# A change to a kernel

A Trainium2 kernel in Tile for eight cores. Each change is traced through the code before it is run; then its result is given, and at the end why.

## The inputs

From the reference program:

~~~python
D_MODEL = 2048
BATCH = 1
SEQ = 256
DEPTH = 1
SB_HEADS = 8
SB_HEAD_DIM = 128
SB_WIDTH = SB_HEADS * SB_HEAD_DIM
Q_BLOCK = 128
S5_WIDTH = 1024
S5_GROUP = 16
S5_GROUPS = S5_WIDTH // S5_GROUP
S5_STATE = 64
ML_HEADS = 4
ML_HEAD_DIM = 256
ML_WIDTH = ML_HEADS * ML_HEAD_DIM
ML_CHUNK = 64
ML_CONV = 4
N_GROUPS = 4
EXPERTS_PER_GROUP = 8
N_EXPERTS = N_GROUPS * EXPERTS_PER_GROUP
TOP_K = 2
EXPERT_FF = 256
EPS = 1e-6
IN_SIZES = (SB_WIDTH, SB_WIDTH, SB_WIDTH,
            S5_WIDTH,
            ML_WIDTH, ML_WIDTH, ML_WIDTH, ML_WIDTH,
            ML_HEADS, ML_HEADS,
            D_MODEL, D_MODEL, D_MODEL)
IN_COLS = sum(IN_SIZES)
kernel_name = "hybrid_sb_s5_mlstm_hmoe_adaln"
~~~

The reference program's inputs, by name, type and shape, before any split over the cores:

~~~text
x: bfloat16 [1, 256, 2048]
c: bfloat16 [1, 2048]
norm_mix_g: bfloat16 [1, 2048]
norm_moe_g: bfloat16 [1, 2048]
final_g: bfloat16 [2048]
w_ada: bfloat16 [1, 2048, 12288]
b_ada: bfloat16 [1, 12288]
w_in: bfloat16 [1, 2048, 14344]
ml_conv: bfloat16 [1, 4, 2048]
ml_i_bias: bfloat16 [1, 4]
ml_f_bias: bfloat16 [1, 4]
s5_lam_re: bfloat16 [1, 64, 64]
s5_lam_im: bfloat16 [1, 64, 64]
s5_log_dt: bfloat16 [1, 64]
s5_b_re: bfloat16 [1, 64, 64, 16]
s5_b_im: bfloat16 [1, 64, 64, 16]
s5_c_re: bfloat16 [1, 64, 16, 64]
s5_c_im: bfloat16 [1, 64, 16, 64]
s5_d: bfloat16 [1, 1024]
s5_w_glu: bfloat16 [1, 1024, 1024]
p_sb: bfloat16 [1, 1024, 2048]
p_s5: bfloat16 [1, 1024, 2048]
p_ml: bfloat16 [1, 1024, 2048]
w_out: bfloat16 [1, 2048, 2048]
moe_w_group: bfloat16 [1, 2048, 4]
moe_b_group: bfloat16 [1, 4]
moe_w_router: bfloat16 [1, 2048, 32]
moe_b_router: bfloat16 [1, 32]
moe_w1: bfloat16 [1, 32, 2048, 256]
moe_w3: bfloat16 [1, 32, 2048, 256]
moe_w2: bfloat16 [1, 32, 256, 2048]
~~~

## The kernel

This version passes the check below. Parts that the changes do not touch are left out, as marked.

~~~python
import numpy as np
import ml_dtypes
from concourse import mybir
import concourse.bass as bass
BF = mybir.dt.bfloat16
F32 = mybir.dt.float32
F16 = mybir.dt.float16
ACT = mybir.ActivationFunctionType
OP = mybir.AluOpType
AX = mybir.AxisListType
MAGIC = 12582912.0
TWO_PI = 6.283185307179586
D = 2048
EPS = 1e-6
CAP = 32
DBG = None
C8 = ("core_a", "core_b", "hbm")
GROUPS = [list(range(8))]
O_Q, O_K, O_V, O_U = 0, 1024, 2048, 3072
O_MQ, O_MK, O_MV, O_MO = 4096, 5120, 6144, 7168
O_IF, O_G = 8192, 8200
def input_shard_spec():
# ... lines 23 to 44 left out
def kernel(tc, ins, outs):
    nc = tc.nc
    out = outs[0]
    V, S, P, T = nc.vector, nc.scalar, nc.gpsimd, nc.tensor
    SYNC = mybir.DependencyInfo(mybir.DependencyClass.Sync, mybir.DependencyReason.DATA)
    pid = nc.partition_id()
    head = pid // 2
    sel_np = np.zeros((4, 8, 2, 128), np.float32)
# ... lines 53 to 55 left out
    sel_dram = nc.inline_tensor(sel_np.reshape(32, 256), name="selhead")
# ... lines 57 to 72 left out
    DEPTH = 3
    def wload(dst, src, eng=None):
        d = (eng or nc.sync).dma_start(out=dst, in_=src)
        if len(bulk) >= DEPTH:
            tc.add_manual_dep(d.ins, bulk[-DEPTH].ins.name, SYNC, reason="throttle")
        for g in gates:
            tc.add_manual_dep(d.ins, g.ins.name, SYNC, reason="gate")
        gates.clear()
        bulk.append(d)
        return d
    import contextlib
    es = contextlib.ExitStack()
    with es:
        es.enter_context(tc.manual_schedule())
        cpool = es.enter_context(tc.sbuf_pool(name="const", bufs=1))
        wpool = es.enter_context(tc.sbuf_pool(name="w", bufs=10))
        psum = es.enter_context(tc.psum_pool(name="ps", bufs=8))
        es_early = contextlib.ExitStack()
        epool = es_early.enter_context(tc.sbuf_pool(name="early", bufs=1))
        def ps(shape=(128, 512), dt=F32, name="ps"):
            return psum.tile(list(shape), dt, name=name, tag="ps")
        def wunit(name):
            return wpool.tile([128, 16, 256], BF, name=name, tag="w8")
        ones_bf = cpool.tile([128, 256], BF, name="ones_bf")
        P.memset(ones_bf[:], 1.0)
        blob = cpool.tile([128, 1192], BF, name="blob")
        id_bf, cmask, ustr, negm = blob[:, 0:128], blob[:, 128:512], blob[:, 512:640], blob[:, 768:1152]
        mC, mB = blob[:, 1152:1160], blob[:, 1160:1192].rearrange("p (a b) -> p a b", a=4)
        neg_half = cpool.tile([128, 4], F32, name="neg_half")
        P.memset(neg_half[:], -0.5)
        vB = cpool.tile([64, 128], BF, name="vB")
        P.memset(vB[:], 0.0)
        ones_f = cpool.tile([128, 256], F32, name="ones_f")
        P.memset(ones_f[:], 1.0)
        id_f = cpool.tile([128, 128], F32, name="id_f")
        P.affine_select(out=id_f[:], in_=ones_f[:, 0:128], pattern=[[-1, 128]], compare_op=OP.is_equal, fill=0.0, base=0, channel_multiplier=1)
        iot = epool.tile([128, 256], F32, name="iot")
        P.iota(iot[:], pattern=[[1, 256]], base=0, channel_multiplier=0, allow_small_or_imprecise_dtypes=True)
        xq = epool.tile([128, 4, 260], F16, name="xq")
        P.memset(xq[:, :, 0:4], 0.0)
        cst = cpool.tile([16, 128], BF, name="cst")
# ... lines 114 to 116 left out
        vA = cpool.tile([24, 128], BF, name="vA")
        nc.scalar.dma_start(out=vA[0:16, :], in_=ins["norm_mix_g"][0, :].rearrange("(k q) -> k q", q=128))
        nc.scalar.dma_start(out=vA[16:24, :], in_=bada[0:4, bass.ds(pid * 2, 2), :])
        xs_ = epool.tile([128, 2, D], BF, name="x", tag="A8")
        for tt in range(2):
# ... lines 122 to 130 left out
        mc = ins["ml_conv"][0].rearrange("j (s r q) -> s j r q", s=2, q=128)
        ldt = cpool.tile([4, 2], BF, name="ldt")
        nc.gpsimd.dma_start(out=ldt[:], in_=ins["s5_log_dt"][0, :].rearrange("(i g) -> i g", g=2))
        for s in range(2):
            nc.gpsimd.dma_start(out=vB[32 + s * 8:40 + s * 8, :], in_=mc[s][:, bass.ds(head * 2, 2), :])
        bnat = [cpool.tile([128, 4, 16], BF, name="bre"), cpool.tile([128, 4, 16], BF, name="bim")]
        cnat = [cpool.tile([128, 64], BF, name="cre"), cpool.tile([128, 64], BF, name="cim")]
        for t_, k_ in zip(bnat, ("s5_b_re", "s5_b_im")):
            nc.gpsimd.dma_start(out=t_[:], in_=ins[k_][0].rearrange("(i g) p h -> (g p) i h", g=2))
        for t_, k_ in zip(cnat, ("s5_c_re", "s5_c_im")):
            nc.gpsimd.dma_start(out=t_[:], in_=ins[k_][0].rearrange("g h p -> (g h) p"))
        ifb = cpool.tile([8, 1], BF, name="ifb")
        nc.gpsimd.dma_start(out=ifb[0:4, :], in_=ins["ml_i_bias"][0, :].rearrange("(a b) -> a b", b=1))
        nc.gpsimd.dma_start(out=ifb[4:8, :], in_=ins["ml_f_bias"][0, :].rearrange("(a b) -> a b", b=1))
        sel = cpool.tile([8, 2, 128], F32, name="sel")
        nc.gpsimd.dma_start(out=sel[:].rearrange("a b c -> a (b c)"), in_=sel_dram[bass.ds(head * 8, 8), :])
        ss1 = cpool.tile([128, 2], F32, name="ss1")
        xnT = cpool.tile([128, 16, 256], F16, name="xnT", tag="X8")
        S.activation(xnT[:, 0:8, :].rearrange("p a b -> p (a b)"), xs_[:, 0, :], ACT.Square, accum_out=ss1[:, 0:1])
        V.scalar_tensor_tensor(xnT[:, 8:16, :].rearrange("p a b -> p (a b)"), xs_[:, 1, :], 1.0, xs_[:, 1, :], OP.mult, OP.mult, accum_out=ss1[:, 1:2])
        id_h = cpool.tile([128, 128], F16, name="id_h")
# ... lines 152 to 154 left out
        cact = cpool.tile([128, 16], F16, name="cact")
        S.activation(cact[:], cps[:, 0:16], ACT.Silu)
        T.transpose(cps[:, 64:88], vA[:], id_bf[0:24, 0:24])
        vecA = cpool.tile([128, 24], F32, name="vecA")
        V.tensor_copy(vecA[:], cps[:, 64:88])
        e1o = cpool.tile([128, 8, 4], F32, name="e1o")
        e2o = cpool.tile([128, 8, 256], F16, name="e2o", tag="E2O")
        y_2 = cpool.tile([128, 2, 8, 256], F16, name="y_2", tag="YA")
        y_sb, y_s5 = y_2[:, 0], y_2[:, 1]
        y_ml = cpool.tile([128, 8, 256], F16, name="y_ml")
        cc1 = es.enter_context(contextlib.ExitStack())
        cc = cc1.enter_context(tc.collective(replica_groups=GROUPS, shared_outs=[e1o[:], e2o[:], y_2[:], y_ml[:]], sems=5))
        sm = list(cc.sems)
        def gather(dst, src, sem, pat="R p f -> S p R f"):
            inc = cc.remote_dma_broadcast_einops(dst, src, remote_sem=sem, repeat=pat)
            cc.wait_inc(sem, inc, acquire=[dst])
        rs1 = cpool.tile([128, 2], F32, name="rs1")
        xn16 = cpool.tile([128, 2, D], F16, name="xn16", tag="T8")
        V.tensor_scalar(rs1[:], ss1[:], 1.0 / D, EPS, OP.mult, OP.add)
        P.tensor_tensor(rs1[:], rs1[:], neg_half[:, 0:2], OP.pow)
        for tt in range(2):
            V.tensor_scalar(xn16[:, tt, :], xs_[:, tt, :], rs1[:, tt:tt + 1], None, OP.mult)
        eps1 = ps(name="eps1")
        def matvec(s):
            for j in range(2):
                for k in range(16):
                    T.matmul(eps1[:, s * 2 + j:s * 2 + j + 1], lhsT=a1[s][:, k, j * 128:(j + 1) * 128], rhs=cact[:, k:k + 1], start=(k == 0), stop=(k == 15))
        matvec(0)
        def xtr(kq):
            xp = ps((128, 1024), F16, "xp")
            for k4 in range(4):
                k = kq * 4 + k4
                for tt in range(2):
                    T.transpose(xp[:, k4 * 256 + tt * 128:k4 * 256 + tt * 128 + 128], xn16[:, tt, k * 128:(k + 1) * 128], id_h[:])
            if kq % 2 == 0:
                V.tensor_copy(xnT[:, kq * 4:kq * 4 + 4, :].rearrange("p a b -> p (a b)"), xp[:])
            else:
                S.copy(xnT[:, kq * 4:kq * 4 + 4, :].rearrange("p a b -> p (a b)"), xp[:])
# ... lines 193 to 195 left out
        vecB = cpool.tile([128, 64], F32, name="vecB")
        V.tensor_copy(vecB[:], vps[:, 0:64])
        dtr = cpool.tile([4, 2, 64], F32, name="dtr")
# ... lines 199 to 201 left out
        dts = cpool.tile([128, 4], F32, name="dts")
        S.activation(dts[:], dps[:, 0:4], ACT.Exp)
        sv = cpool.tile([128, 24, 4], F32, name="sv")
        def c4(i):
            return sv[:, i, :]
        lre, lim = vecB[:, 1:5], vecB[:, 5:9]
# ... lines 208 to 213 left out
        S.activation(c4(TA), c4(A_), ACT.Tanh, scale=0.5)
        S.activation(c4(SH), c4(PH), ACT.Sin, scale=TWO_PI / 2)
        S.activation(c4(SB_), c4(PH), ACT.Sin, scale=TWO_PI)
        xtr(1)
        matvec(1)
        e1i = cpool.tile([128, 4], F32, name="e1i")
# ... lines 220 to 243 left out
        ltri = cpool.tile([128, 128], F32, name="ltri")
        S.copy(ltri[:], blob[:, 640:768])
        dgc = epool.tile([128, 16, 128], BF, name="dgc", tag="A4")
        for s in range(2):
            for j in range(4):
                for r in range(2):
                    P.tensor_scalar(dgc[:, (s * 2 + r) * 4 + j, :], id_bf, vecB[:, 32 + s * 8 + j * 2 + r:33 + s * 8 + j * 2 + r], None, OP.mult)
        win = ins["w_in"][0].rearrange("(k p) c -> p k c", p=128)
        def wl128(t, half, off):
            wload(t[:, :, half * 128:half * 128 + 128], win[:, :, bass.ds(pid * 128 + off, 128)])
        def wl256(t, off, idx):
            wload(t[:], win[:, :, bass.ds(idx * 256 + off, 256)])
        w_uv = wunit("w_uv")
        w_mq, w_mk, w_qk, w_vo = wunit("w_mq"), wunit("w_mk"), wunit("w_qk"), wunit("w_vo")
        w_g = [wunit(f"w_g{b}") for b in range(3)]
        wif = cpool.tile([128, 16, 8], BF, name="wif")
        for hh in range(2):
            wload(w_uv[:, hh * 8:hh * 8 + 8, 0:128], win[:, hh * 8:hh * 8 + 8, bass.ds(pid * 128 + O_U, 128)])
        gates.append(e1_ready)
        wl128(w_qk, 0, O_Q)
        wl128(w_qk, 1, O_K)
        wload(wif[:], win[:, :, O_IF:O_IF + 8])
        wl256(w_mq, O_MQ, head)
        wl256(w_mk, O_MK, head)
        wl128(w_vo, 0, O_V)
        wl128(w_uv, 1, O_MV)
        wl128(w_vo, 1, O_MO)
        wl256(w_g[0], O_G, pid)
        wglu = epool.tile([128, 8, 128], BF, name="wglu")
# ... lines 273 to 275 left out
        wpa = cpool.tile([128, 2, 8, 256], BF, name="wpa", tag="WA")
        wpm = cpool.tile([128, 8, 256], BF, name="wpm")
        wp = [wpa[:, 0], wpa[:, 1], wpm[:]]
        for nm, t_ in (("p_sb", wp[0]), ("p_s5", wp[1]), ("p_ml", wp[2])):
            wload(t_, ins[nm][0].rearrange("(r p) c -> p r c", p=128))
        a2 = {}
        def wlada(q):
            a2[q] = wunit(f"ada{q}")
            for hh in range(2):
                wload(a2[q][:, hh * 8:hh * 8 + 8, :], wada[q][:, hh * 8:hh * 8 + 8, bass.ds(pid * 256, 256)])
        wlada(3)
        wo = wunit("wo")
        for hh in range(2):
# ... lines 289 to 292 left out
        bg = cpool.tile([128, 3, 256], F32, name="bg")
        bgb = cpool.tile([128, 3, 256], BF, name="bgb")
# ... lines 295 to 297 left out
        gng = cpool.tile([128, 256], BF, name="gng")
        nc.gpsimd.dma_start(out=gng[:], in_=ins["norm_moe_g"][0, :].partition_broadcast(128))
        gfin = cpool.tile([128, 256], BF, name="gfin")
        nc.gpsimd.dma_start(out=gfin[:], in_=ins["final_g"][:].partition_broadcast(128))
        brt = cpool.tile([128, 36], BF, name="brt")
        nc.gpsimd.dma_start(out=brt[:, 0:4], in_=ins["moe_b_group"][0, :].partition_broadcast(128))
        nc.gpsimd.dma_start(out=brt[:, 4:36], in_=ins["moe_b_router"][0, :].partition_broadcast(128))
        wrb = cpool.tile([128, 2, 36], BF, name="wrb")
        nc.gpsimd.dma_start(out=wrb[:, :, 0:4], in_=ins["moe_w_group"][0].rearrange("(j p) e -> p j e", p=128))
        nc.gpsimd.dma_start(out=wrb[:, :, 4:36], in_=ins["moe_w_router"][0].rearrange("(j p) e -> p j e", p=128))
        xsl = cpool.tile([128, 2, 256], BF, name="xsl")
        nc.gpsimd.dma_start(out=xsl[:], in_=ins["x"][0].rearrange("(t p) c -> p t c", p=128)[:, :, bass.ds(pid * 256, 256)])
        Asc = cpool.tile([128, 16], F32, name="Asc")
        Ash = cpool.tile([128, 16], F32, name="Ash")
        V.scalar_tensor_tensor(Asc[:].rearrange("p (r j) -> p r j", j=2), e1o[:, :, 2:4], 1.0, vecA[:, 0:16].rearrange("p (r j) -> p r j", j=2), OP.add, OP.mult)
        V.tensor_copy(Ash[:].rearrange("p (r j) -> p r j", j=2), e1o[:, :, 0:2])
        hT = epool.tile([128, 16, 256], F16, name="hT", tag="A8")
        for k in range(16):
            if k % 3 == 2:
                S.activation(hT[:, k, :], xnT[:, k, :], ACT.Identity, bias=Ash[:, k:k + 1], scale=Asc[:, k:k + 1])
            else:
                V.tensor_scalar(hT[:, k, :], xnT[:, k, :], Asc[:, k:k + 1], Ash[:, k:k + 1], OP.mult, OP.add)
        def projT(dst, w):
            for k in range(16):
                T.matmul(dst, lhsT=w(k), rhs=hT[:, k, :], start=(k == 0), stop=(k == 15))
        ups = ps(name="ups")
        projT(ups[:, 0:256], lambda k: w_uv[:, k, 0:128])
        uT = epool.tile([128, 256], F16, name="uT")
        S.copy(uT[:], ups[:, 0:256])
        angrnd = cpool.tile([128, 2, 4, 256], F32, name="angrnd", tag="T8")
        ang, rnd = angrnd[:, 0], angrnd[:, 1]
        cosT = epool.tile([128, 4, 256], F16, name="cosT")
        sinT = epool.tile([128, 4, 256], F16, name="sinT")
# ... lines 331 to 334 left out
        S.activation(ang, rnd, ACT.Sin, scale=TWO_PI / 2)
        S.activation(ang, ang, ACT.Square, scale=2.0 ** 0.5)
        qkp = ps(name="qkp")
        projT(qkp[:, 0:256], lambda k: w_qk[:, k, 0:128])
        projT(qkp[:, 256:512], lambda k: w_qk[:, k, 128:256])
        ifp = ps(name="ifp")
        projT(ifp[0:8, 0:256], lambda k: wif[:, k, :])
        ifs = cpool.tile([8, 256], F32, name="ifs")
        ifb_f = cpool.tile([8, 1], F32, name="ifb_f")
        V.tensor_copy(ifb_f[:], ifb[:])
        V.tensor_scalar(ifs[:], ifp[0:8, 0:256], ifb_f[:], None, OP.add)
        def mproj(s, w):
            mp = ps(name="mp")
            for r in range(2):
                projT(mp[:, r * 256:(r + 1) * 256], lambda k: w[:, k, r * 128:(r + 1) * 128])
            S.copy(xq[:, s * 2:s * 2 + 2, 4:260], mp[:].rearrange("p (a b) -> p a b", a=2))
        V.tensor_scalar(cosT[:], ang, -1.0, 1.0, OP.mult, OP.add)
        bb = cpool.tile([128, 2, 4, 16], F32, name="bb")
        btmp = cpool.tile([128, 4, 16], F32, name="btmp")
        def bc(i):
            return c4(i).unsqueeze(2).to_broadcast([128, 4, 16])
        V.tensor_tensor(bb[:, 0], bnat[0][:], bc(CR), OP.mult)
# ... lines 357 to 361 left out
        bexp = epool.tile([128, 2, 4, 8, 16], BF, name="bexp", tag="D2")
        for ri in range(2):
            V.tensor_tensor(bexp[:, ri], bb[:, ri].unsqueeze(2).to_broadcast([128, 4, 8, 16]), mB.unsqueeze(3).to_broadcast([128, 4, 8, 16]), OP.mult)
        cexp = epool.tile([128, 2, 8, 64], BF, name="cexp", tag="E2")
        for ri in range(2):
            V.tensor_tensor(cexp[:, ri], cnat[ri][:].unsqueeze(1).to_broadcast([128, 8, 64]), mC.unsqueeze(2).to_broadcast([128, 8, 64]), OP.mult)
        mproj(0, w_mq)
        Bm = epool.tile([128, 2, 4, 128], BF, name="Bm")
        bps = ps((128, 1024), BF, "bps")
        for ri in range(2):
# ... lines 372 to 375 left out
        Cm = epool.tile([128, 3, 4, 128], BF, name="Cm")
        cps2 = ps((128, 1024), BF, "cps2")
        for ri in range(2):
# ... lines 379 to 386 left out
        dgD = cpool.tile([128, 128], BF, name="dgD")
        V.tensor_scalar(dgD[:], id_bf, vecB[:, 0:1], None, OP.mult)
        qksb = epool.tile([128, 2, 256], F16, name="qksb")
        S.copy(qksb[:].rearrange("p a b -> p (a b)"), qkp[:])
        bu = [epool.tile([128, 4, 256], F16, name="bur"), epool.tile([128, 4, 256], F16, name="bui")]
        for ri in range(2):
            for h2 in range(2):
                bp = ps(name="bp")
                for q in range(2):
                    T.matmul(bp[:, q * 256:(q + 1) * 256], lhsT=Bm[:, ri, h2 * 2 + q, :], rhs=uT[:], start=True, stop=True)
                S.copy(bu[ri][:, h2 * 2:h2 * 2 + 2, :].rearrange("p a b -> p (a b)"), bp[:])
        zps = ps(name="zps")
        T.matmul(zps[:, 0:256], lhsT=qksb[:, 1, 0:128], rhs=qksb[:, 0, :], start=True, stop=True)
        T.matmul(zps[:, 256:384], lhsT=qksb[:, 1, 128:256], rhs=qksb[:, 0, 128:256], start=True, stop=True)
        zm = epool.tile([128, 384], F32, name="zm")
        V.scalar_tensor_tensor(zm[:], zps[:, 0:384], 128.0 ** -0.5, negm, OP.mult, OP.add)
        sp = epool.tile([128, 384], F32, name="sp")
        V.scalar_tensor_tensor(sp[:], zm[:], -1.0, zm[:], OP.mult, OP.min)
        S.activation(sp[:], sp[:], ACT.Exp)
        t03 = cpool.tile([128, 4, 4, 256], F16, name="s5t", tag="T8")
# ... lines 407 to 416 left out
        lf = epool.tile([128, 256], F32, name="lf")
        le = epool.tile([128, 256], F32, name="le")
        fpre = epool.tile([128, 256], F32, name="fpre")
# ... lines 420 to 426 left out
        mproj(1, w_mk)
        zr = epool.tile([128, 4, 256], F16, name="zr", tag="D2")
        zi = epool.tile([128, 4, 256], F16, name="zi", tag="E2")
# ... lines 430 to 433 left out
        vps3 = ps(name="vps3")
        vsb = epool.tile([128, 2, 128], F16, name="vsb")
        for tt in range(2):
            for k in range(16):
                T.matmul(vps3[:, tt * 128:(tt + 1) * 128], lhsT=hT[:, k, tt * 128:(tt + 1) * 128], rhs=w_vo[:, k, 0:128], start=(k == 0), stop=(k == 15))
        S.copy(vsb[:].rearrange("p a b -> p (a b)"), vps3[:, 0:256])
# ... lines 440 to 449 left out
        wsb = epool.tile([128, 384], F16, name="wsb")
        S.activation(wsb[:], zm[:], ACT.Exp)
        qkT = epool.tile([128, 4, 256], F16, name="qkT")
        for s in range(2):
            cp = ps(name="cp")
            for r in range(2):
                for j in range(4):
                    T.matmul(cp[:, r * 256:(r + 1) * 256], lhsT=dgc[:, (s * 2 + r) * 4 + j, :], rhs=xq[:, s * 2 + r, 1 + j:257 + j], start=(j == 0), stop=(j == 3))
            S.activation(qkT[:, s * 2:s * 2 + 2, :].rearrange("p a b -> p (a b)"), cp[:], ACT.Silu)
        vps2 = ps(name="vps2")
        vml = epool.tile([128, 2, 128], F16, name="vml")
        for tt in range(2):
            for k in range(16):
                T.matmul(vps2[:, tt * 128:(tt + 1) * 128], lhsT=hT[:, k, tt * 128:(tt + 1) * 128], rhs=w_uv[:, k, 128:256], start=(k == 0), stop=(k == 15))
        S.copy(vml[:].rearrange("p a b -> p (a b)"), vps2[:, 0:256])
        yps = ps(name="yps")
        T.matmul(yps[:, 0:256], lhsT=dgD[:], rhs=uT[:], start=True, stop=False)
# ... lines 467 to 469 left out
        yg = cpool.tile([128, 256], F16, name="yg")
        S.activation(yg[:], yps[:, 0:256], ACT.Gelu_apprx_tanh)
        gather(e2o[:], yg[:], sm[1])
        ops_ = ps(name="ops_")
        projT(ops_[:, 0:256], lambda k: w_vo[:, k, 128:256])
        th = epool.tile([128, 256], F32, name="th")
        S.activation(th[:], ops_[:, 0:256], ACT.Tanh, scale=0.5)
        Bc = epool.tile([128, 256], F32, name="Bc")
        V.tensor_tensor_scan(Bc[:], ones_f[:], lf[:], 0.0, OP.mult, OP.add)
        aa = epool.tile([128, 256], F32, name="aa")
        V.tensor_tensor(aa[:], ib[:, 0:256], Bc[:], OP.subtract)
        Mx = epool.tile([128, 256], F32, name="Mx")
        V.tensor_tensor_scan(Mx[:], aa[:], aa[:], 0.0, OP.max, OP.max)
        en = epool.tile([128, 256], F32, name="en")
        V.tensor_tensor(en[:], Bc[:], Mx[:], OP.add)
        S.activation(en[:], en[:], ACT.Exp, scale=-1.0)
        ap_ = cpool.tile([128, 2], F32, name="ap_")
        jnk = epool.tile([128, 128], F32, name="jnk")
        for b in range(2):
            V.scalar_tensor_tensor(jnk[:], aa[:, b * 128:(b + 1) * 128], 1.0, id_f[:], OP.mult, OP.mult, accum_out=ap_[:, b:b + 1])
        dT = epool.tile([128, 384], F32, name="dT")
        V.tensor_scalar(dT[:, 0:256], Mx[:], ap_[:, 0:1], 0.0, OP.subtract, OP.max)
        V.tensor_scalar(dT[:, 256:384], Mx[:, 128:256], ap_[:, 1:2], 0.0, OP.subtract, OP.max)
        dTb = epool.tile([128, 384], F16, name="dTb")
# ... lines 494 to 500 left out
        wml = epool.tile([128, 384], F16, name="wml")
# ... lines 502 to 505 left out
        yso = cpool.tile([128, 256], F16, name="yso")
        V.tensor_copy(yso[:], ysp[:, 0:256])
        gather(y_sb, yso[:], sm[3])
        gth = cpool.tile([128, 3, 512], F16, name="gth")
        def gate(b):
            gp = ps(name="gp")
            for r in range(2):
                projT(gp[:, r * 256:(r + 1) * 256], lambda k: w_g[b][:, k, r * 128:(r + 1) * 128])
            S.activation(gth[:, b, :], gp[:], ACT.Tanh, scale=0.5)
        gate(0)
# ... lines 516 to 524 left out
        th2 = epool.tile([128, 256], F32, name="th2")
        S.activation(th2[:], gps[:, 0:256], ACT.Tanh, scale=0.5)
        V.tensor_scalar(th2[:], th2[:], 0.5, 0.5, OP.mult, OP.add)
        y5o = cpool.tile([128, 256], F16, name="y5o")
# ... lines 529 to 536 left out
        ymo = cpool.tile([128, 256], F16, name="ymo")
        V.tensor_tensor(ymo[:], ndp[:, 0:256], en[:], OP.mult)
        gather(y_ml[:], ymo[:], sm[2])
        gate(2)
        def adavec(i, w):
            ap2 = ps(name="ap2")
            for k in range(16):
                T.matmul(ap2[:, 0:256], lhsT=cbc[:, k, :], rhs=w[:, k, :], start=(k == 0), stop=(k == 15))
            V.tensor_tensor(bg[:, i, :], ap2[:, 0:256], bgb[:, i, :], OP.add)
# ... lines 546 to 549 left out
        sh2l = cpool.tile([128, 2], F32, name="sh2l")
        V.tensor_tensor(sh2l[:], sh2p[:, 0:2], vecA[:, 22:24], OP.add)
        es_early.close()
        lpool = es.enter_context(tc.sbuf_pool(name="late", bufs=1, reuse_waits="tile"))
        iosl = lpool.tile([128, CAP], F32, name="iosl")
        P.iota(iosl[:], pattern=[[1, CAP]], base=0, channel_multiplier=0, allow_small_or_imprecise_dtypes=True)
        cc1.close()
        e4t = cpool.tile([128, 2, 8, 256], F16, name="e4o", tag="X8")
        e4o = [e4t[:, 0], e4t[:, 1]]
        e4s = cpool.tile([128, 8, 2], F32, name="e4s")
        e5b = cpool.tile([128, 8, 512], F16, name="e5b", tag="T8")
        e5a = cpool.tile([128, 8, 110], F32, name="e5a", tag="E2O")
        cc2 = contextlib.ExitStack()
        cc = cc2.enter_context(tc.collective(replica_groups=GROUPS, shared_outs=[e4t[:], e4s[:], e5a[:], e5b[:]], sems=5))
        sm = list(cc.sems)
        def gather(dst, src, sem, pat="R p f -> S p R f"):
            inc = cc.remote_dma_broadcast_einops(dst, src, remote_sem=sem, repeat=pat)
            cc.wait_inc(sem, inc, acquire=[dst])
        cbc = lpool.tile([128, 16, 128], F16, name="cbc")
        S.copy(cbc[:], cact[:].unsqueeze(2).to_broadcast([128, 16, 128]))
        w1t, w3t, w2t = [], [], []
        for e in range(4):
            for nm, lst in (("moe_w1", w1t), ("moe_w3", w3t)):
                t_ = wunit(f"{nm}{e}")
# ... lines 574 to 576 left out
        macc = lpool.tile([128, 512], F32, name="macc", tag="N2")
        mtmp = lpool.tile([128, 512], F32, name="mtmp", tag="O2")
        e4i = [lpool.tile([128, 256], F16, name="e4i0"), lpool.tile([128, 256], F16, name="e4i1")]
        gather(e4s[:], sh2l[:], sm[0])
        wrf = lpool.tile([128, 2, 36], F32, name="wrf")
        V.tensor_copy(wrf[:], wrb[:])
        shl = lpool.tile([128, 2, 128], F32, name="shl")
# ... lines 584 to 593 left out
        e5f = lpool.tile([128, 110], F32, name="e5f")
# ... lines 595 to 611 left out
        x2 = lpool.tile([128, 2, 256], F32, name="x2")
        xsf = lpool.tile([128, 2, 256], F32, name="xsf", tag="N2")
        e5ib = lpool.tile([128, 512], F16, name="e5ib")
        sq = lpool.tile([128, 256], F32, name="sq")
        for tt in range(2):
# ... lines 617 to 626 left out
        sh2 = lpool.tile([128, 16], F32, name="sh2")
        V.tensor_copy(sh2[:].rearrange("p (r j) -> p r j", j=2), e4s[:])
        xsT = lpool.tile([128, 2, 256], F32, name="xsT", tag="O2")
        for tt in range(2):
# ... lines 631 to 635 left out
        for tt in range(2):
# ... lines 637 to 642 left out
        for e in range(4):
            if e < 2:
                t_ = wpool.tile([128, 2, D], BF, name=f"moew2{e}", tag="w8")
            else:
                t_ = cpool.tile([128, 2, D], BF, name=f"moew2{e}", tag="YA" if e == 2 else "WA")
# ... lines 648 to 650 left out
        rt = lpool.tile([128, 110], F32, name="rt")
        V.tensor_reduce(rt[:], e5a[:].rearrange("p r f -> p f r"), AX.X, OP.add)
        rr = lpool.tile([128, 2], F32, name="rr")
# ... lines 654 to 656 left out
        bias = lpool.tile([128, 36], F32, name="bias")
        V.tensor_tensor(bias[:], rt[:, 74:110], brt[:], OP.add)
        lg = lpool.tile([128, 2, 36], F32, name="lg")
        for tt in range(2):
            V.scalar_tensor_tensor(lg[:, tt, :], rtv[:, tt, 0:36], rr[:, tt:tt + 1], bias[:], OP.mult, OP.add)
        el = lpool.tile([128, 2, 8], F32, name="el")
        V.tensor_copy(el[:], lg[:, :, bass.ds(head * 8 + 4, 8)])
        gl = lpool.tile([128, 2, 1], F32, name="gl")
        V.tensor_copy(gl[:], lg[:, :, bass.ds(head, 1)])
        gm = lpool.tile([128, 2, 1], F32, name="gm")
        V.tensor_reduce(gm[:], lg[:, :, 0:4], AX.X, OP.max)
        isg = lpool.tile([128, 2, 1], F32, name="isg")
        V.tensor_tensor(isg[:], gl[:], gm[:], OP.is_equal)
        m1 = lpool.tile([128, 2, 1], F32, name="m1")
        V.tensor_reduce(m1[:], el[:], AX.X, OP.max)
        eq = lpool.tile([128, 2, 8], F32, name="eq")
        V.tensor_tensor(eq[:], el[:], m1[:].to_broadcast([128, 2, 8]), OP.is_equal)
        e2_ = lpool.tile([128, 2, 8], F32, name="e2_")
        V.scalar_tensor_tensor(e2_[:], eq[:], -1e30, el[:], OP.mult, OP.add)
        m2 = lpool.tile([128, 2, 1], F32, name="m2")
        V.tensor_reduce(m2[:], e2_[:], AX.X, OP.max)
        msk = lpool.tile([128, 2, 8], F32, name="msk")
# ... lines 679 to 681 left out
        s4 = lpool.tile([128, 2, 4], F32, name="s4")
        s4b = lpool.tile([128, 2, 4], BF, name="s4b")
        V.tensor_copy(s4b[:], msk[:, :, bass.ds(sub, 4)])
        V.tensor_copy(s4[:], msk[:, :, bass.ds(sub, 4)])
        al = lpool.tile([128, 3, 2, 4, 8], F32, name="al")
        am = lpool.tile([128, 3, 2, 4], F32, name="am")
        mskb = lpool.tile([128, 2, 32], BF, name="mskb")
        cmax = lpool.tile([1, 1], F32, name="cmax")
        cnt = lpool.tile([1, 1], mybir.dt.int32, name="cnt")
        def bc8(i):
            return am[:, i].unsqueeze(3).to_broadcast([128, 2, 4, 8])
        def count_tokens():
            ev = lg[:, :, 4:36].rearrange("p t (g e) -> p t g e", g=4)
            V.tensor_reduce(am[:, 0], ev, AX.X, OP.max)
# ... lines 696 to 706 left out
        ge = lpool.tile([128, 2, 4], F32, name="ge")
        gs = lpool.tile([128, 2, 1], F32, name="gs")
        ex = lpool.tile([128, 2, 8], F32, name="ex")
        d2 = lpool.tile([128, 2, 1], F32, name="d2")
        g4 = lpool.tile([128, 2, 4], F32, name="g4")
# ... lines 712 to 725 left out
        e6o = [lpool.tile([128, 8, 256], F16, name="e6o0"), lpool.tile([128, 8, 256], F16, name="e6o1")]
        e7o = [lpool.tile([128, 8, 129], F32, name="e7o0"), lpool.tile([128, 8, 129], F32, name="e7o1")]
        e7i = [lpool.tile([128, 129], F32, name="e7i0"), lpool.tile([128, 129], F32, name="e7i1")]
        cc3 = contextlib.ExitStack()
        cc = cc3.enter_context(tc.collective(replica_groups=GROUPS, shared_outs=[e6o[0][:], e6o[1][:], e7o[0][:], e7o[1][:]], sems=4))
        sm = list(cc.sems)
        def gather(dst, src, sem, pat="R p f -> S p R f"):
            inc = cc.remote_dma_broadcast_einops(dst, src, remote_sem=sem, repeat=pat)
            cc.wait_inc(sem, inc, acquire=[dst])
# ... lines 735 to 738 left out
        pos = lpool.tile([128, 8], F32, name="pos")
        V.tensor_copy(pos[:], pp[:, 0:8])
        rsel = lpool.tile([128, 2, 4], F32, name="rsel")
# ... lines 742 to 744 left out
        Sg = lpool.tile([128, 8, CAP], F16, name="Sg")
        Sc = lpool.tile([128, 8, CAP], F16, name="Sc")
        seq = lpool.tile([128, 8, CAP], F32, name="seq")
        hg = lpool.tile([128, 16, 128], F16, name="hg")
        Gm = lpool.tile([128, 256], F16, name="Gm")
        hid = lpool.tile([128, 4, 2, CAP], F16, name="hid")
        sil = lpool.tile([128, 4, 2, CAP], F16, name="sil")
        ye = lpool.tile([128, D], F16, name="ye")
        e6i = [lpool.tile([128, 8, 256], F16, name="e6i0", tag="M4"), lpool.tile([128, 8, 256], F16, name="e6i1", tag="P4")]
# ... lines 754 to 807 left out
        x3 = lpool.tile([128, 2, 256], F32, name="x3")
        s7 = lpool.tile([128, 2], F32, name="s7")
        fo = cpool.tile([128, 2, 8, 256], BF, name="fo", tag="X8")
# ... lines 811 to 831 left out
        FSO = [e6o[0][:], e6o[1][:], e7o[0][:], e7o[1][:]]
# ... lines 833 to 842 left out
~~~

## The check

Each version is built for the chip and then run in the instruction-level simulator with its race detector on. The run must end, and the outputs must be finite and agree with the reference within bounds. A version can fail by a data race, a semaphore race, a deadlock, NaN or inf, wrong values, a read of memory that it has not written, or a refusal by the build. The simulator fills memory that was never written with NaN and refuses most reads of bytes that still belong to an earlier tile. Tile gives a tile its slot at its first write; tiles of one tag take their slots in the order in which the code first writes them, while other ready work may be reordered; a deadlock over slots is found when the kernel is built.

## Change 1, to the kernel above

~~~diff
--- before.py
+++ after.py
@@ -2,6 +2,7 @@
 import ml_dtypes
 from concourse import mybir
 import concourse.bass as bass
+from concourse.replica_groups import get_cc_xor_peer_info
 BF = mybir.dt.bfloat16
 F32 = mybir.dt.float32
 F16 = mybir.dt.float16
@@ -49,6 +50,8 @@
     SYNC = mybir.DependencyInfo(mybir.DependencyClass.Sync, mybir.DependencyReason.DATA)
     pid = nc.partition_id()
     head = pid // 2
+    par = pid % 2
+    opp = 1 - par
     sel_np = np.zeros((4, 8, 2, 128), np.float32)
     for h in range(4):
         sel_np[h, h, 0, :] = 1.0
@@ -108,7 +111,7 @@
         P.affine_select(out=id_f[:], in_=ones_f[:, 0:128], pattern=[[-1, 128]], compare_op=OP.is_equal, fill=0.0, base=0, channel_multiplier=1)
         iot = epool.tile([128, 256], F32, name="iot")
         P.iota(iot[:], pattern=[[1, 256]], base=0, channel_multiplier=0, allow_small_or_imprecise_dtypes=True)
-        xq = epool.tile([128, 4, 260], F16, name="xq")
+        xq = epool.tile([128, 2, 260], F16, name="xq")
         P.memset(xq[:, :, 0:4], 0.0)
         cst = cpool.tile([16, 128], BF, name="cst")
         nc.scalar.dma_start(out=blob[:], in_=cb_dram[:, :])
@@ -128,22 +131,15 @@
         nc.gpsimd.dma_start(out=vB[0:1, :], in_=ins["s5_d"][0:1, :])
         nc.gpsimd.dma_start(out=vB[1:5, :], in_=ins["s5_lam_re"][0].rearrange("(i g) p -> i (g p)", g=2))
         nc.gpsimd.dma_start(out=vB[5:9, :], in_=ins["s5_lam_im"][0].rearrange("(i g) p -> i (g p)", g=2))
-        mc = ins["ml_conv"][0].rearrange("j (s r q) -> s j r q", s=2, q=128)
         ldt = cpool.tile([4, 2], BF, name="ldt")
         nc.gpsimd.dma_start(out=ldt[:], in_=ins["s5_log_dt"][0, :].rearrange("(i g) -> i g", g=2))
-        for s in range(2):
-            nc.gpsimd.dma_start(out=vB[32 + s * 8:40 + s * 8, :], in_=mc[s][:, bass.ds(head * 2, 2), :])
+        nc.gpsimd.dma_start(out=vB[32:40, :], in_=ins["ml_conv"][0].rearrange("j (b q) -> j b q", q=128)[:, bass.ds(par * 8 + head * 2, 2), :])
         bnat = [cpool.tile([128, 4, 16], BF, name="bre"), cpool.tile([128, 4, 16], BF, name="bim")]
         cnat = [cpool.tile([128, 64], BF, name="cre"), cpool.tile([128, 64], BF, name="cim")]
         for t_, k_ in zip(bnat, ("s5_b_re", "s5_b_im")):
             nc.gpsimd.dma_start(out=t_[:], in_=ins[k_][0].rearrange("(i g) p h -> (g p) i h", g=2))
         for t_, k_ in zip(cnat, ("s5_c_re", "s5_c_im")):
             nc.gpsimd.dma_start(out=t_[:], in_=ins[k_][0].rearrange("g h p -> (g h) p"))
-        ifb = cpool.tile([8, 1], BF, name="ifb")
-        nc.gpsimd.dma_start(out=ifb[0:4, :], in_=ins["ml_i_bias"][0, :].rearrange("(a b) -> a b", b=1))
-        nc.gpsimd.dma_start(out=ifb[4:8, :], in_=ins["ml_f_bias"][0, :].rearrange("(a b) -> a b", b=1))
-        sel = cpool.tile([8, 2, 128], F32, name="sel")
-        nc.gpsimd.dma_start(out=sel[:].rearrange("a b c -> a (b c)"), in_=sel_dram[bass.ds(head * 8, 8), :])
         ss1 = cpool.tile([128, 2], F32, name="ss1")
         xnT = cpool.tile([128, 16, 256], F16, name="xnT", tag="X8")
         S.activation(xnT[:, 0:8, :].rearrange("p a b -> p (a b)"), xs_[:, 0, :], ACT.Square, accum_out=ss1[:, 0:1])
@@ -162,16 +158,33 @@
         y_2 = cpool.tile([128, 2, 8, 256], F16, name="y_2", tag="YA")
         y_sb, y_s5 = y_2[:, 0], y_2[:, 1]
         y_ml = cpool.tile([128, 8, 256], F16, name="y_ml")
+        xA = cpool.tile([128, 2, 256], F16, name="xA")
+        xB = cpool.tile([128, 2, 256], F16, name="xB")
+        xC = cpool.tile([128, 2, 512], F16, name="xC")
+        xD = cpool.tile([128, 2, 256], F16, name="xD")
         cc1 = es.enter_context(contextlib.ExitStack())
-        cc = cc1.enter_context(tc.collective(replica_groups=GROUPS, shared_outs=[e1o[:], e2o[:], y_2[:], y_ml[:]], sems=5))
+        cc = cc1.enter_context(tc.collective(replica_groups=GROUPS, shared_outs=[e1o[:], e2o[:], y_2[:], y_ml[:], xA[:], xB[:], xC[:], xD[:]], sems=9))
         sm = list(cc.sems)
         def gather(dst, src, sem, pat="R p f -> S p R f"):
             inc = cc.remote_dma_broadcast_einops(dst, src, remote_sem=sem, repeat=pat)
             cc.wait_inc(sem, inc, acquire=[dst])
+        def pair_send(dst, src, sem):
+            incs = set()
+            for arm in tc.SwitchCoreId([mybir.EngineType.Pool], n=128):
+                to = get_cc_xor_peer_info(arm.logical, 1, node_id_4=arm.node_id_4)
+                cc.remote_dma(dst[:, arm.logical % 2, :], src, remote_sem=sem, pid=to.peer_pid, routing_id=to.peer_routing_id, dma_engine_mask=to.peer_dma_mask)
+                incs.add(bin(to.peer_dma_mask).count("1"))
+            (inc,) = incs
+            cc.wait_inc(sem, inc, acquire=[dst[:]])
         rs1 = cpool.tile([128, 2], F32, name="rs1")
         xn16 = cpool.tile([128, 2, D], F16, name="xn16", tag="T8")
         V.tensor_scalar(rs1[:], ss1[:], 1.0 / D, EPS, OP.mult, OP.add)
         P.tensor_tensor(rs1[:], rs1[:], neg_half[:, 0:2], OP.pow)
+        ifb = cpool.tile([8, 1], BF, name="ifb")
+        nc.gpsimd.dma_start(out=ifb[0:4, :], in_=ins["ml_i_bias"][0, :].rearrange("(a b) -> a b", b=1))
+        nc.gpsimd.dma_start(out=ifb[4:8, :], in_=ins["ml_f_bias"][0, :].rearrange("(a b) -> a b", b=1))
+        sel = cpool.tile([8, 2, 128], F32, name="sel")
+        nc.gpsimd.dma_start(out=sel[:].rearrange("a b c -> a (b c)"), in_=sel_dram[bass.ds(head * 8, 8), :])
         for tt in range(2):
             V.tensor_scalar(xn16[:, tt, :], xs_[:, tt, :], rs1[:, tt:tt + 1], None, OP.mult)
         eps1 = ps(name="eps1")
@@ -243,31 +256,23 @@
         V.tensor_tensor(c4(CI), c4(TMP), c4(RDEN), OP.mult)
         ltri = cpool.tile([128, 128], F32, name="ltri")
         S.copy(ltri[:], blob[:, 640:768])
-        dgc = epool.tile([128, 16, 128], BF, name="dgc", tag="A4")
-        for s in range(2):
-            for j in range(4):
-                for r in range(2):
-                    P.tensor_scalar(dgc[:, (s * 2 + r) * 4 + j, :], id_bf, vecB[:, 32 + s * 8 + j * 2 + r:33 + s * 8 + j * 2 + r], None, OP.mult)
+        dgc = epool.tile([128, 8, 128], BF, name="dgc", tag="A4")
+        for j in range(4):
+            for r in range(2):
+                P.tensor_scalar(dgc[:, r * 4 + j, :], id_bf, vecB[:, 32 + j * 2 + r:33 + j * 2 + r], None, OP.mult)
         win = ins["w_in"][0].rearrange("(k p) c -> p k c", p=128)
-        def wl128(t, half, off):
-            wload(t[:, :, half * 128:half * 128 + 128], win[:, :, bass.ds(pid * 128 + off, 128)])
         def wl256(t, off, idx):
-            wload(t[:], win[:, :, bass.ds(idx * 256 + off, 256)])
-        w_uv = wunit("w_uv")
-        w_mq, w_mk, w_qk, w_vo = wunit("w_mq"), wunit("w_mk"), wunit("w_qk"), wunit("w_vo")
+            for hh in range(2):
+                wload(t[:, hh * 8:hh * 8 + 8, :], win[:, hh * 8:hh * 8 + 8, bass.ds(idx * 256 + off, 256)])
+        w_a, w_b, w_c, w_d = wunit("w_a"), wunit("w_b"), wunit("w_c"), wunit("w_d")
         w_g = [wunit(f"w_g{b}") for b in range(3)]
         wif = cpool.tile([128, 16, 8], BF, name="wif")
-        for hh in range(2):
-            wload(w_uv[:, hh * 8:hh * 8 + 8, 0:128], win[:, hh * 8:hh * 8 + 8, bass.ds(pid * 128 + O_U, 128)])
+        wl256(w_a, O_U, par * 16 + head)
         gates.append(e1_ready)
-        wl128(w_qk, 0, O_Q)
-        wl128(w_qk, 1, O_K)
+        wl256(w_b, O_Q, par * 4 + head)
         wload(wif[:], win[:, :, O_IF:O_IF + 8])
-        wl256(w_mq, O_MQ, head)
-        wl256(w_mk, O_MK, head)
-        wl128(w_vo, 0, O_V)
-        wl128(w_uv, 1, O_MV)
-        wl128(w_vo, 1, O_MO)
+        wl256(w_c, O_MQ, par * 4 + head)
+        wl256(w_d, O_V, par * 16 + head)
         wl256(w_g[0], O_G, pid)
         wglu = epool.tile([128, 8, 128], BF, name="wglu")
         wload(wglu[:], ins["s5_w_glu"][0].rearrange("(r p) c -> p r c", p=128))
@@ -320,10 +325,20 @@
         def projT(dst, w):
             for k in range(16):
                 T.matmul(dst, lhsT=w(k), rhs=hT[:, k, :], start=(k == 0), stop=(k == 15))
-        ups = ps(name="ups")
-        projT(ups[:, 0:256], lambda k: w_uv[:, k, 0:128])
-        uT = epool.tile([128, 256], F16, name="uT")
-        S.copy(uT[:], ups[:, 0:256])
+        def proj2(w, dst, snd, sem):
+            pp2 = ps(name="pp2")
+            for r in range(2):
+                projT(pp2[:, r * 256:(r + 1) * 256], lambda k: w[:, k, r * 128:(r + 1) * 128])
+            pv = pp2[:].rearrange("p (c t) -> p c t", c=2)
+            S.copy(snd[:], pv[:, bass.ds(opp, 1), :])
+            S.copy(dst[:, bass.ds(par, 1), :], pv[:, bass.ds(par, 1), :])
+            pair_send(dst, snd[:, 0, :], sem)
+        sA = cpool.tile([128, 1, 256], F16, name="sA")
+        sB = cpool.tile([128, 1, 256], F16, name="sB")
+        sC = cpool.tile([128, 512], F16, name="sC")
+        sD = cpool.tile([128, 2, 128], F16, name="sD")
+        proj2(w_a, xA, sA, sm[5])
+        uT = xA[:, 0, :]
         angrnd = cpool.tile([128, 2, 4, 256], F32, name="angrnd", tag="T8")
         ang, rnd = angrnd[:, 0], angrnd[:, 1]
         cosT = epool.tile([128, 4, 256], F16, name="cosT")
@@ -334,21 +349,9 @@
         S.activation(sinT[:], rnd, ACT.Sin, scale=TWO_PI)
         S.activation(ang, rnd, ACT.Sin, scale=TWO_PI / 2)
         S.activation(ang, ang, ACT.Square, scale=2.0 ** 0.5)
-        qkp = ps(name="qkp")
-        projT(qkp[:, 0:256], lambda k: w_qk[:, k, 0:128])
-        projT(qkp[:, 256:512], lambda k: w_qk[:, k, 128:256])
+        proj2(w_b, xB, sB, sm[6])
         ifp = ps(name="ifp")
         projT(ifp[0:8, 0:256], lambda k: wif[:, k, :])
-        ifs = cpool.tile([8, 256], F32, name="ifs")
-        ifb_f = cpool.tile([8, 1], F32, name="ifb_f")
-        V.tensor_copy(ifb_f[:], ifb[:])
-        V.tensor_scalar(ifs[:], ifp[0:8, 0:256], ifb_f[:], None, OP.add)
-        def mproj(s, w):
-            mp = ps(name="mp")
-            for r in range(2):
-                projT(mp[:, r * 256:(r + 1) * 256], lambda k: w[:, k, r * 128:(r + 1) * 128])
-            S.copy(xq[:, s * 2:s * 2 + 2, 4:260], mp[:].rearrange("p (a b) -> p a b", a=2))
-        V.tensor_scalar(cosT[:], ang, -1.0, 1.0, OP.mult, OP.add)
         bb = cpool.tile([128, 2, 4, 16], F32, name="bb")
         btmp = cpool.tile([128, 4, 16], F32, name="btmp")
         def bc(i):
@@ -365,7 +368,15 @@
         cexp = epool.tile([128, 2, 8, 64], BF, name="cexp", tag="E2")
         for ri in range(2):
             V.tensor_tensor(cexp[:, ri], cnat[ri][:].unsqueeze(1).to_broadcast([128, 8, 64]), mC.unsqueeze(2).to_broadcast([128, 8, 64]), OP.mult)
-        mproj(0, w_mq)
+        V.tensor_scalar(cosT[:], ang, -1.0, 1.0, OP.mult, OP.add)
+        ifs = cpool.tile([8, 256], F32, name="ifs")
+        ifb_f = cpool.tile([8, 1], F32, name="ifb_f")
+        V.tensor_copy(ifb_f[:], ifb[:])
+        V.tensor_scalar(ifs[:], ifp[0:8, 0:256], ifb_f[:], None, OP.add)
+        mp = ps(name="mp")
+        for r in range(2):
+            projT(mp[:, r * 256:(r + 1) * 256], lambda k: w_c[:, k, r * 128:(r + 1) * 128])
+        S.copy(xq[:, :, 4:260], mp[:].rearrange("p (a b) -> p a b", a=2))
         Bm = epool.tile([128, 2, 4, 128], BF, name="Bm")
         bps = ps((128, 1024), BF, "bps")
         for ri in range(2):
@@ -386,18 +397,24 @@
         V.tensor_scalar(Cm[:, 2], cv[:, 1], -1.0, None, OP.mult)
         dgD = cpool.tile([128, 128], BF, name="dgD")
         V.tensor_scalar(dgD[:], id_bf, vecB[:, 0:1], None, OP.mult)
-        qksb = epool.tile([128, 2, 256], F16, name="qksb")
-        S.copy(qksb[:].rearrange("p a b -> p (a b)"), qkp[:])
+        cp = ps(name="cp")
+        for r in range(2):
+            for j in range(4):
+                T.matmul(cp[:, r * 256:(r + 1) * 256], lhsT=dgc[:, r * 4 + j, :], rhs=xq[:, r, 1 + j:257 + j], start=(j == 0), stop=(j == 3))
         bu = [epool.tile([128, 4, 256], F16, name="bur"), epool.tile([128, 4, 256], F16, name="bui")]
         for ri in range(2):
             for h2 in range(2):
                 bp = ps(name="bp")
                 for q in range(2):
-                    T.matmul(bp[:, q * 256:(q + 1) * 256], lhsT=Bm[:, ri, h2 * 2 + q, :], rhs=uT[:], start=True, stop=True)
+                    T.matmul(bp[:, q * 256:(q + 1) * 256], lhsT=Bm[:, ri, h2 * 2 + q, :], rhs=uT, start=True, stop=True)
                 S.copy(bu[ri][:, h2 * 2:h2 * 2 + 2, :].rearrange("p a b -> p (a b)"), bp[:])
+        S.activation(sC[:], cp[:], ACT.Silu)
+        V.tensor_copy(xC[:, bass.ds(par, 1), :], sC[:].unsqueeze(1))
+        pair_send(xC, sC[:], sm[7])
+        qkT = xC[:].rearrange("p s (r t) -> p (s r) t", r=2)
         zps = ps(name="zps")
-        T.matmul(zps[:, 0:256], lhsT=qksb[:, 1, 0:128], rhs=qksb[:, 0, :], start=True, stop=True)
-        T.matmul(zps[:, 256:384], lhsT=qksb[:, 1, 128:256], rhs=qksb[:, 0, 128:256], start=True, stop=True)
+        T.matmul(zps[:, 0:256], lhsT=xB[:, 1, 0:128], rhs=xB[:, 0, :], start=True, stop=True)
+        T.matmul(zps[:, 256:384], lhsT=xB[:, 1, 128:256], rhs=xB[:, 0, 128:256], start=True, stop=True)
         zm = epool.tile([128, 384], F32, name="zm")
         V.scalar_tensor_tensor(zm[:], zps[:, 0:384], 128.0 ** -0.5, negm, OP.mult, OP.add)
         sp = epool.tile([128, 384], F32, name="sp")
@@ -424,7 +441,6 @@
         V.scalar_tensor_tensor(sp[:], zm[:], 0.0, sp[:], OP.max, OP.add)
         S.activation(le[:], le[:], ACT.Ln, bias=1.0)
         V.scalar_tensor_tensor(lf[:], ib[:, 256:512], 0.0, le[:], OP.min, OP.subtract)
-        mproj(1, w_mk)
         zr = epool.tile([128, 4, 256], F16, name="zr", tag="D2")
         zi = epool.tile([128, 4, 256], F16, name="zi", tag="E2")
         for i in range(4):
@@ -432,11 +448,15 @@
             V.tensor_tensor_scan(zr[:, i, :], rb, t0[:, i, :], 0.0, OP.mult, OP.add)
             V.tensor_tensor_scan(zi[:, i, :], rb, t2[:, i, :], 0.0, OP.mult, OP.add)
         vps3 = ps(name="vps3")
-        vsb = epool.tile([128, 2, 128], F16, name="vsb")
         for tt in range(2):
             for k in range(16):
-                T.matmul(vps3[:, tt * 128:(tt + 1) * 128], lhsT=hT[:, k, tt * 128:(tt + 1) * 128], rhs=w_vo[:, k, 0:128], start=(k == 0), stop=(k == 15))
-        S.copy(vsb[:].rearrange("p a b -> p (a b)"), vps3[:, 0:256])
+                T.matmul(vps3[:, tt * 256:(tt + 1) * 256], lhsT=hT[:, k, tt * 128:(tt + 1) * 128], rhs=w_d[:, k, :], start=(k == 0), stop=(k == 15))
+        vv = vps3[:].rearrange("p (t c) -> p t c", t=2)
+        S.copy(sD[:], vv[:, :, bass.ds(opp * 128, 128)])
+        S.copy(xD[:].rearrange("p s (t c) -> p s t c", t=2)[:, bass.ds(par, 1)], vv[:, :, bass.ds(par * 128, 128)].unsqueeze(1))
+        pair_send(xD, sD[:].rearrange("p t c -> p (t c)"), sm[8])
+        vsb = xD[:, 0, :].rearrange("p (t c) -> p t c", t=2)
+        vml = xD[:, 1, :].rearrange("p (t c) -> p t c", t=2)
         pr = [bu[0][:], bu[1][:], t1, t3]
         V.tensor_tensor(pr[0], zr[:], cosT[:], OP.mult)
         V.tensor_tensor(pr[1], zi[:], sinT[:], OP.mult)
@@ -449,31 +469,23 @@
         V.tensor_tensor(zm[:], zm[:], rps[:, 0:384], OP.subtract)
         wsb = epool.tile([128, 384], F16, name="wsb")
         S.activation(wsb[:], zm[:], ACT.Exp)
-        qkT = epool.tile([128, 4, 256], F16, name="qkT")
-        for s in range(2):
-            cp = ps(name="cp")
+        gth = cpool.tile([128, 3, 512], F16, name="gth")
+        def gate(b):
+            gp = ps(name="gp")
             for r in range(2):
-                for j in range(4):
-                    T.matmul(cp[:, r * 256:(r + 1) * 256], lhsT=dgc[:, (s * 2 + r) * 4 + j, :], rhs=xq[:, s * 2 + r, 1 + j:257 + j], start=(j == 0), stop=(j == 3))
-            S.activation(qkT[:, s * 2:s * 2 + 2, :].rearrange("p a b -> p (a b)"), cp[:], ACT.Silu)
-        vps2 = ps(name="vps2")
-        vml = epool.tile([128, 2, 128], F16, name="vml")
-        for tt in range(2):
-            for k in range(16):
-                T.matmul(vps2[:, tt * 128:(tt + 1) * 128], lhsT=hT[:, k, tt * 128:(tt + 1) * 128], rhs=w_uv[:, k, 128:256], start=(k == 0), stop=(k == 15))
-        S.copy(vml[:].rearrange("p a b -> p (a b)"), vps2[:, 0:256])
+                projT(gp[:, r * 256:(r + 1) * 256], lambda k: w_g[b][:, k, r * 128:(r + 1) * 128])
+            S.activation(gth[:, b, :], gp[:], ACT.Tanh, scale=0.5)
+        gate(0)
         yps = ps(name="yps")
-        T.matmul(yps[:, 0:256], lhsT=dgD[:], rhs=uT[:], start=True, stop=False)
+        T.matmul(yps[:, 0:256], lhsT=dgD[:], rhs=uT, start=True, stop=False)
         for q in range(4):
             for i in range(4):
                 T.matmul(yps[:, 0:256], lhsT=Cm[:, (0, 1, 2, 2)[q], i, :], rhs=pr[q][:, i, :], start=False, stop=(q == 3 and i == 3))
         yg = cpool.tile([128, 256], F16, name="yg")
         S.activation(yg[:], yps[:, 0:256], ACT.Gelu_apprx_tanh)
         gather(e2o[:], yg[:], sm[1])
-        ops_ = ps(name="ops_")
-        projT(ops_[:, 0:256], lambda k: w_vo[:, k, 128:256])
         th = epool.tile([128, 256], F32, name="th")
-        S.activation(th[:], ops_[:, 0:256], ACT.Tanh, scale=0.5)
+        S.activation(th[:], xA[:, 1, :], ACT.Tanh, scale=0.5)
         Bc = epool.tile([128, 256], F32, name="Bc")
         V.tensor_tensor_scan(Bc[:], ones_f[:], lf[:], 0.0, OP.mult, OP.add)
         aa = epool.tile([128, 256], F32, name="aa")
@@ -506,13 +518,6 @@
         yso = cpool.tile([128, 256], F16, name="yso")
         V.tensor_copy(yso[:], ysp[:, 0:256])
         gather(y_sb, yso[:], sm[3])
-        gth = cpool.tile([128, 3, 512], F16, name="gth")
-        def gate(b):
-            gp = ps(name="gp")
-            for r in range(2):
-                projT(gp[:, r * 256:(r + 1) * 256], lambda k: w_g[b][:, k, r * 128:(r + 1) * 128])
-            S.activation(gth[:, b, :], gp[:], ACT.Tanh, scale=0.5)
-        gate(0)
         ndp = ps(name="ndp")
         T.matmul(ndp[:, 0:256], lhsT=vml[:, 0, :], rhs=wml[:, 0:256], start=True, stop=False)
         T.matmul(ndp[:, 128:256], lhsT=vml[:, 1, :], rhs=wml[:, 256:384], start=False, stop=True)
@@ -570,7 +575,7 @@
         w1t, w3t, w2t = [], [], []
         for e in range(4):
             for nm, lst in (("moe_w1", w1t), ("moe_w3", w3t)):
-                t_ = wunit(f"{nm}{e}")
+                t_ = wunit(f"{nm}{e}") if e < 3 else cpool.tile([128, 16, 256], BF, name=f"{nm}{e}", tag="WA" if nm == "moe_w1" else "YA")
                 for hh in range(2):
                     wload(t_[:, hh * 8:hh * 8 + 8, :], ins[nm][0, e].rearrange("(k p) f -> p k f", p=128)[:, hh * 8:hh * 8 + 8, :])
                 lst.append(t_)
@@ -641,10 +646,7 @@
         gather(e5b[:], e5ib[:], sm[4])
         adavec(2, a2[5])
         for e in range(4):
-            if e < 2:
-                t_ = wpool.tile([128, 2, D], BF, name=f"moew2{e}", tag="w8")
-            else:
-                t_ = cpool.tile([128, 2, D], BF, name=f"moew2{e}", tag="YA" if e == 2 else "WA")
+            t_ = wpool.tile([128, 2, D], BF, name=f"moew2{e}", tag="w8")
             for hh in range(2):
                 wload(t_[:, hh, :], ins["moe_w2"][0, e, hh * 128:(hh + 1) * 128, :])
             w2t.append(t_)
~~~

### Trace

1. The hunks, in order.
- Import of `get_cc_xor_peer_info`; new `par`, `opp`.
- `xq` shrinks to two blocks; conv rows become one DMA into `vB[32:40]`.
- `ifb` and `sel` loads move below `rs1`.
- New const tiles `xA`, `xB`, `xC`, `xD`; `sems=9`; new `pair_send`.
- `dgc` has 8 blocks. Tag `w8`: `w_a..w_d` replace five units.
- `proj2`, `sA..sD`; `uT` becomes a view; `qkp`, `mproj`, `qksb` go.
- One conv in bank `cp`, swapped through `xC`; `zps` reads `xB`.
- `vps3` widens to 512 columns; `vsb`, `vml` become views of `xD`; `vps2`, `ops_` go; `gate(0)` moves up.
- Expert 3's w1/w3 go to tags `WA`/`YA`; all four `moew2` go to `w8`.

2. Weight columns. `wl256(w_a, O_U, par * 16 + head)` starts at 3072 for par 0 and 3072+4096 = 7168 = `O_MO` for par 1. `w_b`: 0 or 1024 = `O_K`. `w_c`: 4096 or 5120 = `O_MK`. `w_d`: 2048 or 6144 = `O_MV`. Adding `head*256` covers the pair's two 128-column slices, since `pid*128 = head*256 + par*128`. Right for pid 0, 3 and 7.

3. Conv rows. The source is `[4, 2, 128]` at block `par*8+head*2`, which fills eight rows in j, r order. `dgc` block `r*4+j` takes `vecB` column `32+j*2+r`: (0,0) gives 32, (1,1) gives 35, (3,1) gives 39. All lie in the rows loaded. The zero memset of `vB` covers rows 40 to 47, which `dgc` no longer reads.

4. Exchange layout. In `proj2`, `pp2` column block c belongs to the core of parity c. The local copy puts block `par` into `dst[:, par]`; the send puts block `opp` into the peer's `dst[:, arm.logical % 2]`, the sender's slot. Core 0 then holds u in `xA[:,0]` and the gate projection from core 1 in `xA[:,1]`. The uses `uT = xA[:, 0, :]` and the Tanh of `xA[:, 1, :]` agree. For `xC` the whole 512 columns go, so `qkT` is q blocks, then k blocks, the old order. For `xD`, views with s=0 and s=1 give v and mlstm v in `(t c)` order, matching `sD`.

5. PSUM. Does the second group's `start` spoil the first in the same bank? In `pp2`, group r=0 finishes its 16 matmuls before r=1 starts, and the Trainium skill (PSUM) states that `first_mm` clears bits, not data. `vps3` has `tt*256:(tt+1)*256`, ending at 512 fp32, exactly one 2 KiB bank. The evacuations are on ScalarE, which may read PSUM.

6. Can the pair deadlock or read early? Each core issues its send before `cc.wait_inc(sem, inc, acquire=[dst[:]])`, and semaphores 5, 6, 7, 8 each serve one exchange in the same order on both cores. `sems=9` covers index 8. Remote and local writes fall in different halves. The send sources `sA..sD` have no tag-mates and are written once. `acquire` names the whole tile before its readers. The increment is the mask's bit count, and `(inc,) = incs` demands one value over all arms; the Trainium skill does not say what this helper increments, so nothing is charged to it.

7. Tags `WA` and `YA`. Expert 3's w1 and w3 are now first written before merge code whose tiles `macc` and `mtmp` follow. Is this a slot cycle? The loads sit on the sync queue and wait for the last readers of `wpa` and `y_2`. Those readers need projection weights whose loads are issued earlier, plus the gathered outputs, not expert weights. The merge body is left out, so its details are not judged; no printed edge closes a cycle. Each tile is 8192 bytes, as its tag already is. In `w8`, one unit fewer early, two fewer w1/w3 units and two more `moew2` follow the same rotation.

8. Space. Const gains `xA` 1024, `xB` 1024, `xC` 2048, `xD` 1024, `sA` 512, `sB` 512, `sC` 1024, `sD` 512: 7680 bytes per partition. What shrinks or goes (`xq`, `dgc`, `uT`, `qksb`, `vsb`, `vml`, `qkT`) was in `epool`, which closes before `lpool` opens. So the early peak is nearly level, but does the late peak still fit? It must be added.

9. Const before the change, printed tiles, one per tag:
- `ones_bf` to `id_f`, `cst`, `vA`: 5216.
- `ldt`, `bnat`, `cnat`, `ifb`, `sel`, `ss1`: 1550, sum 6766.
- `xnT` 8192, `id_h` 256, `cact` 32, `vecA` 96, `e1o` 128: 15470.
- `e2o` 4096, `y_2` 8192, `y_ml` 4096, `rs1` 8, `xn16` 8192: 40054.
- `vecB`, `dtr`, `dts`, `sv`, `e1i`, `ltri`, `wif`: 42006.
- `wpa` 8192, `wpm` 4096, `bg` 3072, `bgb` 1536: 58902.
- `gng`, `gfin`, `brt`, `wrb`, `xsl`, `Asc`, `Ash`: 61294.
- `ifs`, `ifb_f`, `bb`, `btmp`, `dgD`: 63346.
- four outgoing y tiles 2048, `ap_`, `gth` 3072, `e4s`, `sh2l`: 68546.
The w pool is 10 x 8192 = 81920.

10. Late pool, printed tiles, tags `N2` and `O2` counted once:
- `iosl`, `cbc`, `macc`, `mtmp`, `e4i`: 9344.
- `wrf`, `shl`, `e5f`, `x2`, `e5ib`, `sq`, `sh2`: 15256.
- routing tiles from `rt` to `g4`: 2368, sum 17624.
- `e6o` 8192, `e7o` 8256, `e7i` 1032: 35104.
- `pos`, `rsel`, `Sg`, `Sc`, `seq`: 37216.
- `hg` 4096, `Gm`, `hid`, `sil` 1536, `ye` 4096, `e6i` 8192: 55136.
- `x3`, `s7`: 57192.

11. Before: 68546 + 81920 + 57192 = 207658. The Trainium skill (SBUF) gives about 208 KiB usable per partition on trn2, 224 less 16 of descriptor scratch: 212992 bytes. The earlier version has 5334 bytes left, consistent with its passing. After: 215338, over by 2346, even with every tile in left-out lines counted as nothing. Early peak for comparison: printed early tiles fall from about 56096 to about 48400, so that side stays near 206500 and fits. No removed tile was in const or late, and moving `moew2` does not lower the size of `WA` or `YA`, since `wpa`, `y_2` and expert 3's tiles each need 8192.

12. Weighing. Columns, layouts, banks and exchange order close on printed lines. The space sum does not: the receive and send tiles live in `cpool` to the end, beside `lpool`. The doubt left is the approximate limit and how the pools are laid out. The forecast is that allocation of the late pool fails at build time, before any run.

Verdict before the run: the build refuses it (chance of passing: 27 in 100).

### Result

The version was refused by the build.

~~~text
ValueError: Not enough space for pool "late" with 56.21875 kb per partition, max_allocated=0 in MemoryType.SB. There was 53.125 kb per partition left
Pool allocated at kernel.py:608
~~~

## Trying a fix

Steps 11 and 12 found this fault. Pool "late" needs 56.21875 kb against 53.125 left, so 3168 bytes are missing after `xA` to `sD` joined `cpool`. Const must shrink by that; scratch whose printed uses end before `es_early.close()` can supply it without touching the exchange.

~~~diff
--- before.py
+++ after.py
@@ -135,6 +135,6 @@
         nc.gpsimd.dma_start(out=ldt[:], in_=ins["s5_log_dt"][0, :].rearrange("(i g) -> i g", g=2))
         nc.gpsimd.dma_start(out=vB[32:40, :], in_=ins["ml_conv"][0].rearrange("j (b q) -> j b q", q=128)[:, bass.ds(par * 8 + head * 2, 2), :])
-        bnat = [cpool.tile([128, 4, 16], BF, name="bre"), cpool.tile([128, 4, 16], BF, name="bim")]
-        cnat = [cpool.tile([128, 64], BF, name="cre"), cpool.tile([128, 64], BF, name="cim")]
+        bnat = [epool.tile([128, 4, 16], BF, name="bre"), epool.tile([128, 4, 16], BF, name="bim")]
+        cnat = [epool.tile([128, 64], BF, name="cre"), epool.tile([128, 64], BF, name="cim")]
         for t_, k_ in zip(bnat, ("s5_b_re", "s5_b_im")):
             nc.gpsimd.dma_start(out=t_[:], in_=ins[k_][0].rearrange("(i g) p h -> (g p) i h", g=2))
@@ -184,5 +184,5 @@
         nc.gpsimd.dma_start(out=ifb[0:4, :], in_=ins["ml_i_bias"][0, :].rearrange("(a b) -> a b", b=1))
         nc.gpsimd.dma_start(out=ifb[4:8, :], in_=ins["ml_f_bias"][0, :].rearrange("(a b) -> a b", b=1))
-        sel = cpool.tile([8, 2, 128], F32, name="sel")
+        sel = epool.tile([8, 2, 128], F32, name="sel")
         nc.gpsimd.dma_start(out=sel[:].rearrange("a b c -> a (b c)"), in_=sel_dram[bass.ds(head * 8, 8), :])
         for tt in range(2):
@@ -353,6 +353,6 @@
         ifp = ps(name="ifp")
         projT(ifp[0:8, 0:256], lambda k: wif[:, k, :])
-        bb = cpool.tile([128, 2, 4, 16], F32, name="bb")
-        btmp = cpool.tile([128, 4, 16], F32, name="btmp")
+        bb = epool.tile([128, 2, 4, 16], F32, name="bb")
+        btmp = epool.tile([128, 4, 16], F32, name="btmp")
         def bc(i):
             return c4(i).unsqueeze(2).to_broadcast([128, 4, 16])
@@ -370,5 +370,5 @@
             V.tensor_tensor(cexp[:, ri], cnat[ri][:].unsqueeze(1).to_broadcast([128, 8, 64]), mC.unsqueeze(2).to_broadcast([128, 8, 64]), OP.mult)
         V.tensor_scalar(cosT[:], ang, -1.0, 1.0, OP.mult, OP.add)
-        ifs = cpool.tile([8, 256], F32, name="ifs")
+        ifs = epool.tile([8, 256], F32, name="ifs")
         ifb_f = cpool.tile([8, 1], F32, name="ifb_f")
         V.tensor_copy(ifb_f[:], ifb[:])
@@ -396,5 +396,5 @@
         V.tensor_scalar(Cm[:, 1], cv[:, 0], -1.0, None, OP.mult)
         V.tensor_scalar(Cm[:, 2], cv[:, 1], -1.0, None, OP.mult)
-        dgD = cpool.tile([128, 128], BF, name="dgD")
+        dgD = epool.tile([128, 128], BF, name="dgD")
         V.tensor_scalar(dgD[:], id_bf, vecB[:, 0:1], None, OP.mult)
         cp = ps(name="cp")
~~~

`bnat` and `cnat` free 512 bytes, `sel` and `ifs` 2048, `bb` and `btmp` 768, `dgD` 256: 3584 in all against 3168 missing, so 416 remain. Const plus early keeps its sum, so the early peak stays. The remaining risks are a late use of a moved tile in a left-out line, likely absent, and a fault of the pair exchange or the `w8`, `WA` and `YA` rotation that the refusal hid. Chance of passing: 66 in 100.

The patched version passed the check.

The patch cures the fault: the late pool fits and the exchange hidden behind the refusal passes. "Const must shrink by that" is too strong, since a smaller late or `w` pool would serve as well. That `sel` and `ifs` have no late use was a guess at left-out lines. The patch gives up no part of the change. The hunks were not run singly, nor the patched version on a chip.

## Why change 1 failed

The rule is in the message: a pool must fit into what the live pools leave. The code decides which those are: `cpool` and the `w` pool live to the end, while `es_early.close()` gives back `epool` before `lpool` opens. So the bytes that the change freed in `epool` bought the late phase nothing. Before the change nothing guarded these lines but slack: 62080 bytes would be left, 4512 more than needed.

On a chip. The build refuses this version, so no program exists and nothing reaches a chip.

The trace in hindsight. The forecast was right. Steps 8 to 11 decided it. Step 11 is false in two values: "5334 bytes left" was 4512, and "over by 2346" is 3168. Step 10 gives 57192 for the late pool; rounding each printed late tile up to 32 bytes adds 376 and gives the message's size exactly. The remaining 446 bytes lie on the const side or in the limit; the same rounding of printed const tiles explains 286, and 160 stay unassigned, so the exact limit that step 12 doubts stays open. Step 7 rests partly on left-out merge lines. The patched version keeps the columns, exchanges and `WA`/`YA` use of steps 2 to 7, and it passed the check.

To carry over. When a change moves working buffers into a pool that lives to the end, add up every phase separately, rounding each tile to its allocation unit: bytes freed in a pool that closes early do not pay for a later pool.
